# A change to a kernel

A Trainium2 kernel in raw Bass. Each change is traced through the code before it is run; then its result is given, and at the end why.

## The inputs

From the reference program:

~~~python
D_MODEL = 1024
BATCH = 1
SEQ = 512
DEPTH = 2
MEM_LEN = 256
D_FF = 2816
D_CONV = 512
CONV_WIDTH = 31
D_SGU = 512
SGU_GROUPS = 4
SGU_CHUNK = 128
SGU_GROUP_DIM = D_SGU // SGU_GROUPS
NSA_HEADS = 8
NSA_KV_GROUPS = 2
NSA_HEADS_PER_GROUP = NSA_HEADS // NSA_KV_GROUPS
NSA_HEAD_DIM = 64
CMP_LEN = 32
CMP_STRIDE = 16
SEL_BLOCK = 64
TOP_N = 16
WINDOW = 512
Q_BLOCK = 128
X_HEADS = 4
X_HEAD_DIM = 128
N_BRANCHES = 3
NEG_INF = -1e30
FORCE_SCORE = 1e4
EPS = 1e-6
COLS_CONV = 2 * D_CONV
COLS_SGU = 2 * D_SGU
COLS_Q = NSA_HEADS * NSA_HEAD_DIM
COLS_KV = 3 * 2 * NSA_KV_GROUPS * NSA_HEAD_DIM
COLS_NSA_GATE = NSA_HEADS * 3
COLS_MERGE = N_BRANCHES * D_MODEL
IN_COLS = COLS_CONV + COLS_SGU + COLS_Q + COLS_KV + COLS_NSA_GATE + COLS_MERGE
SPLITS = [COLS_CONV,
          COLS_CONV + COLS_SGU,
          COLS_CONV + COLS_SGU + COLS_Q,
          COLS_CONV + COLS_SGU + COLS_Q + COLS_KV,
          COLS_CONV + COLS_SGU + COLS_Q + COLS_KV + COLS_NSA_GATE]
~~~

The reference program's inputs, by name, type and shape:

~~~text
x: float32 [1, 512, 1024]
mem: float32 [1, 256, 1024]
norm_ffn1: float32 [2, 1024]
ffn1_wi: float32 [2, 1024, 5632]
ffn1_wo: float32 [2, 2816, 1024]
norm_mix: float32 [2, 1024]
w_in: float32 [2, 1024, 6424]
conv_w: float32 [2, 31, 512]
conv_b: float32 [2, 512]
conv_ln_g: float32 [2, 512]
conv_ln_b: float32 [2, 512]
conv_out: float32 [2, 512, 1024]
sgu_norm: float32 [2, 512]
sgu_ws: float32 [2, 4, 128, 128]
sgu_b: float32 [2, 4, 128]
sgu_out: float32 [2, 512, 1024]
nsa_q_norm: float32 [2, 64]
nsa_k_norm: float32 [2, 3, 64]
cmp_pe: float32 [2, 2, 32, 64]
cmp_w1: float32 [2, 2, 2048, 64]
cmp_w2: float32 [2, 2, 64, 64]
nsa_out: float32 [2, 512, 1024]
w_out: float32 [2, 1024, 1024]
norm_xattn: float32 [2, 1024]
mem_norm: float32 [2, 1024]
xq: float32 [2, 1024, 512]
xkv: float32 [2, 1024, 1024]
xq_norm: float32 [2, 128]
xk_norm: float32 [2, 128]
xo: float32 [2, 512, 1024]
norm_ffn2: float32 [2, 1024]
ffn2_wi: float32 [2, 1024, 5632]
ffn2_wo: float32 [2, 2816, 1024]
~~~

## The kernel

This version passes the check below. Parts that the changes do not touch are left out, as marked.

~~~python
from contextlib import ExitStack
import concourse.bass as bass
from concourse import mybir
F32 = mybir.dt.float32
F32R = mybir.dt.float32r
BF16 = mybir.dt.bfloat16
ALU = mybir.AluOpType
ACT = mybir.ActivationFunctionType
AX_X = mybir.AxisListType.X
P = 128
EPS = 1e-6
NEG = -1e30
class Signal:
    def __init__(self, ctx, nc, name, per_layer, lead=0):
        self.sem = ctx.enter_context(nc.semaphore(name))
        self.name, self.per_layer, self.lead, self.given = name, per_layer, lead, 0
    def at(self, layer, n):
        return layer * self.per_layer + (self.lead + n)
def trunk(nc, x, mem, norm_ffn1, ffn1_wi, ffn1_wo, norm_mix, w_in, conv_w, conv_b, conv_ln_g,
          conv_ln_b, conv_out, sgu_norm, sgu_ws, sgu_b, sgu_out, nsa_q_norm, nsa_k_norm, cmp_pe,
          cmp_w1, cmp_w2, nsa_out, w_out, norm_xattn, mem_norm, xq, xkv, xq_norm, xk_norm, xo,
          norm_ffn2, ffn2_wi, ffn2_wo, out):
    _, T, D = x.shape
    L = norm_ffn1.shape[0]
    M = mem.shape[1]
    F = ffn1_wo.shape[1]
    CONV_W, DC = conv_w.shape[1:]
    GROUPS, CHUNK = sgu_b.shape[1:]
    DS = sgu_norm.shape[1]
    DH = nsa_q_norm.shape[1]
    XDH = xq_norm.shape[1]
    CMP_LEN = cmp_pe.shape[2]
    HEADS = nsa_out.shape[1] // DH
    KVG = 2
    CMP_STRIDE = CMP_LEN // 2
    NCMP = (T - CMP_LEN) // CMP_STRIDE + 1
    assert T == 512 and D == 1024 and DC == 512 and DS == 512 and CHUNK == P and GROUPS == 4
    assert DH == 64 and HEADS == 8 and XDH == P and M == 256 and F % P == 0 and NCMP == 31
    KD = D // P
    KB = DC // P
    TT = T // P
    FT = F // P
    C_SGU, C_Q = 2 * DC, 2 * DC + 2 * DS
    C_KV = C_Q + HEADS * DH
    C_NG = C_KV + 6 * KVG * DH
    C_MG = C_NG + 3 * HEADS
    PAIRS = HEADS // KVG
    slope = [2.0 ** (-8.0 * (h + 1) / HEADS) for h in range(HEADS)]
    CH = [8, 8, FT - 16]
    FFN = 2 * FT + 3 * KD
    U_MIX = FFN
    U_KV, U_QP = U_MIX, U_MIX + 6
    U_NG = U_QP + 4
    U_CONV = U_NG + 2
    U_SGU = U_CONV + 8
    U_B = U_SGU + 8
    U_A = U_B + 16
    U_C = U_A + 16
    U_WO = U_C + 16
    U_XQ = U_WO + 8
    U_XKV = U_XQ + 4
    U_XO = U_XKV + 8
    U_F2 = U_XO + 8
    U = U_F2 + FFN
    assert U % 4 == 0
    ctx = ExitStack()
    with ctx:
        def sb(name, shape, dt=F32):
            return ctx.enter_context(nc.sbuf_tensor(name, shape, dt))
# ... lines 70 to 78 left out
        convb = sb("convb", [P, 4 * (T + CONV_W - 1) + 4 * T])
        qT = sb("qT", [P, 4, T])
        kT = sb("kT", [P, 2, T])
        VW = DH + 1
        vtok = sb("vtok", [P, 4, 4 * VW])
        KOFF = [sum(T - P * m for m in range(k)) for k in range(TT + 1)]
        prob = sb("prob", [P, 2 * KOFF[TT]])
        att = prob[:, 0:4 * T].rearrange("p (a b t) -> p a b t", a=2, b=2)
        kvc = att[:, 1, :, :]
        tmp3 = sb("tmp3", [P, 3, T])
        nmx = sb("nmx", [P, TT, 3 * HEADS])
        nmH = sb("nmH", [3 * HEADS, T], F32R)
        nmL = sb("nmL", [3 * HEADS, T], F32R)
        rstd = sb("rstd", [P, T])
        rv = sb("rv", [P, T])
        sacc = sb("sacc", [P, T])
        sq = sb("sq", [P, 2, T])
        tb = sb("tb", [P, 2, T])
        tab = sb("tab", [P, T])
        wsT = sb("wsT", [P, 4, P])
        wsn = sb("wsn", [P, 4, P])
        bbc = sb("bbc", [P, 4, P])
        ident = sb("ident", [P, P])
        ones = sb("ones", [P, P])
        bdon = sb("bdon", [P, P])
        tri = sb("tri", [P, P])
        tabc = sb("tabc", [P, 4, NCMP])
        valid = sb("valid", [P, 4])
        eps = sb("eps", [P, 1])
        w2 = sb("w2", [P, 2, DH])
        hc = sb("hc", [P, 2, 32])
        kcn = sb("kcn", [P, 32])
        vcs = sb("vcs", [32, KVG, VW])
        pos = sb("pos", [P, TT])
        cend = sb("cend", [32, 1])
        kbias = sb("kbias", [P, HEADS, TT])
        cbias = sb("cbias", [32, HEADS])
        qbias = sb("qbias", [P, TT, HEADS, 3])
        identB = sb("identB", [P, P], BF16)
        identR = sb("identR", [32, 3 * HEADS], F32R)
        maskT = sb("maskT", [P, P], BF16)
        maskC = sb("maskC", [32, T], BF16)
        gates = sb("gates", [P, TT, 3 * HEADS])
        cs = sb("cs", [P, 8, NCMP])
        ow = sb("ow", [P, 2, 6])
        g8 = sb("g8", [P, 2])
        mst = sb("mst", [P, 2])
        NP_ROWS = 126
        NPAR = NP_ROWS + 4 * CONV_W
        pall = sb("pall", [P, L, NPAR])
        par = sb("par", [P, NPAR])
        TP = T + CONV_W - 1
# ... lines 131 to 144 left out
        kx = kT[:, :, :].rearrange("p a t -> p (a t)").rearrange("p (h m) -> p h m", h=4)
# ... lines 146 to 150 left out
        def merged_tile(h, gx, k):
            return (h if k < 4 else gx)[:, k, :]
        def xnorm_tile(h, gx, k):
            return (gx if k < 4 else h)[:, k, :]
        ctab = convb[:, 0:4 * P].rearrange("p (a c) -> p a c", a=4)
        G_F1, G_MIX, G_X, G_MEM, G_F2 = 0, 8, 16, 24, 32
        P_CB, P_LG, P_LB, P_SG = 40, 44, 48, 52
        P_XQ, P_XK, P_NQ, P_NK, P_PE, P_CW = 56, 57, 58, 59, 62, NP_ROWS
        def col(c, rows=slice(0, P)):
            return par[rows, c:c + 1]
        pg = ctx.enter_context(nc.psum_tensor("pg", [P, 4, T], F32))
        pA = ctx.enter_context(nc.psum_tensor("pA", [P, 4, T], F32))
        pS, pT, pO = pA[:, 0:2, :], pA[:, 2, :], pA[:, 3, :]
        NSTAT = 20
        NSC = HEADS * TT + PAIRS
        ITEMS = 3 * HEADS
        def item(i):
            return i // 6, i // 3 % 2, i % 3
        PAIR_AT = {6 * j + 8: j for j in range(PAIRS - 1)}
# ... lines 170 to 177 left out
        STEP = {key: n for n, key in enumerate(order)}
        NSTEP = len(STEP)
# ... lines 180 to 182 left out
        XSTEP = {key: n for n, key in enumerate(order + [("turn", 2), ("turn", 3)])}
# ... lines 184 to 186 left out
        def sig(name, per_layer, lead=0):
            s = Signal(ctx, nc, name, per_layer, lead)
            signals.append(s)
            return s
# ... lines 191 to 234 left out
        st_mm = sig("st_mm", NSTEP)
        st_out = sig("st_out", NSTEP)
# ... lines 237 to 252 left out
        xst_mm = sig("xst_mm", len(XSTEP))
# ... lines 254 to 260 left out
        consts = ctx.enter_context(nc.semaphore("consts"))
        pro_ld = ctx.enter_context(nc.semaphore("pro_ld"))
        pro_par = ctx.enter_context(nc.semaphore("pro_par"))
        pro_tr = ctx.enter_context(nc.semaphore("pro_tr"))
        pro_cp = ctx.enter_context(nc.semaphore("pro_cp"))
        fin_tr = ctx.enter_context(nc.semaphore("fin_tr"))
        fin_cp = ctx.enter_context(nc.semaphore("fin_cp"))
        stored = ctx.enter_context(nc.semaphore("stored"))
        pconst = ctx.enter_context(nc.semaphore("pconst"))
        def inc(ins, s, n=1):
            s.given += n
            return ins.then_inc(s.sem, n)
        def times(count, *sigs):
            for s in sigs:
                s.given += count
        def wait(eng, s, layer, n):
            eng.wait_ge(s.sem, s.at(layer, n))
        block = ctx.enter_context(nc.Block())
        BR = {"B": 4, "A": 0, "C": 4}
        CT = KB - 1
        B_LAG, A_LAG = 2, 4
        @block.sync
        def _(sp):
# ... lines 284 to 292 left out
            for half in range(2):
                cols = slice(half * DH, (half + 1) * DH)
                for g, at in ((nsa_q_norm.rearrange("l (a c) -> a l c", a=1), P_NQ),
# ... lines 296 to 298 left out
                    n = g.shape[0]
                    sp.dma_start(ctab[at:at + n, 0:L, cols], g).then_inc(pro_par, 16)
            for j in range(4):
                sp.dma_start(ctab[j * CONV_W:(j + 1) * CONV_W, L:2 * L, :],
                             conv_w[:, :, j * P:(j + 1) * P].rearrange("l k c -> k l c"))\
                  .then_inc(pro_par, 16)
            def k_rows(w):
                return w.rearrange("(k p) c -> p k c", p=P)
            def unit(l, u, i, src, kt=KD):
                s = u % 2
                wait(sp, split_l, l, u - 1 + 4 * i)
                half = kt // 2
                for h in (1, 0):
                    inc(sp.dma_start(raw[:, s, h * half:(h + 1) * half, :], src(h, half)),
                        landed[s], 16)
            def cols_of(w, c0):
                def src(h, half):
                    return k_rows(w)[:, h * half:(h + 1) * half, c0:c0 + P]
                return src
            def at_col(w, c0, width=P):
                def src(h, half):
                    return k_rows(w)[:, h * half:(h + 1) * half, bass.ds(c0, width)]
                return src
# ... lines 322 to 338 left out
            with sp.Fori(0, L) as l:
# ... lines 340 to 342 left out
                def load_small(dst, src):
                    inc(sp.dma_start(dst, src), small, 16)
# ... lines 345 to 354 left out
                def pair_cols(j):
                    def src(h, half):
                        return k_rows(win)[:, :, C_Q + (j + 4 * h) * DH:C_Q + (j + 4 * h + 1) * DH]
                    return src
# ... lines 359 to 399 left out
                for u0, w, n, kt in ((U_WO, w_out[l], 8, KD), (U_XQ, xq[l], 4, KD),
                                     (U_XKV, xkv[l], 8, KD), (U_XO, xo[l], 8, 4)):
                    with sp.Fori(0, n // 4) as i:
                        for c in range(4):
                            unit(l, u0 + c, i, at_col(w, i * (4 * P) + c * P), kt)
                    times(32 * 2 * (n // 4 - 1), *landed)
                ffn(l, U_F2, wi2, wo2)
# ... lines 407 to 411 left out
        def _(pool):
            pool.memset(ident[:, :], 0.0)
            pool.memset(ones[:, :], 1.0)
            pool.memset(bdon[:, :], 0.0)
            pool.memset(tri[:, :], 1.0)
            pool.memset(valid[:, :], 1.0)
            pool.memset(eps[:, :], EPS)
            pool.memset(vcs[:, :, :], 1.0)
            pool.memset(tb[:, 0, 0:P], 0.0)
            pool.memset(tb[:, 1, :], 0.0)
            pool.iota(pos[:, :], pattern=[[P, TT]], base=0, channel_multiplier=1,
                      allow_small_or_imprecise_dtypes=True)
            pool.iota(cend[:, :], pattern=[[0, 1]], base=CMP_LEN - 1,
                      channel_multiplier=CMP_STRIDE, allow_small_or_imprecise_dtypes=True)
            pool.iota(tab[:, :], pattern=[[1, T]], base=-(T - P), channel_multiplier=-1,
                      allow_small_or_imprecise_dtypes=True)
            pool.iota(tabc[:, :, :], pattern=[[-P, 4], [CMP_STRIDE, NCMP]], base=CMP_LEN - 1,
                      channel_multiplier=-1, allow_small_or_imprecise_dtypes=True)
            pool.drain().then_inc(pconst, 1)
            pool.wait_ge(pconst, 1)
            pool.memset(bdon[0:DH, 0:DH], 1.0)
            pool.drain().then_inc(pconst, 1)
            pool.wait_ge(pconst, 2)
            pool.memset(bdon[DH:P, DH:P], 1.0)
            pool.drain().then_inc(pconst, 1)
            pool.wait_ge(pconst, 3)
            pool.affine_select(out=ident[:, :], in_=ident[:, :], compare_op=ALU.not_equal, fill=1.0,
                               base=0, pattern=[[-1, P]], channel_multiplier=1)
            pool.affine_select(out=tri[:, :], in_=tri[:, :], compare_op=ALU.is_ge, fill=0.0,
# ... lines 441 to 455 left out
            def low(l, s, i=0):
                wait(pool, split_h, l, s + 1 + 4 * i)
                inc(pool.tensor_tensor(wL[:, s % 4, :, :], raw[:, s % 2, :, :],
                                       wH[:, s % 4, :, :].bitcast(F32), ALU.subtract), split_l)
            def lows(l, first, last):
                with pool.Fori(0, (last - first) // 4) as i:
                    for s in range(4):
                        low(l, first + s, i)
                times(last - first - 4, split_l)
            with pool.Fori(0, L) as l:
                lows(l, 0, U_SGU + 4)
                wait(pool, cin_in, l, 1)
                k, o, term = 0, cacc[:, CT, :], prob[:, 4 * T:5 * T]
                for u in range(U_SGU + 4, U_A):
                    low(l, u)
                    for _ in range(2 if u < U_B + 12 else 1):
                        if k == CONV_W:
                            break
                        w = col(P_CW + CT * CONV_W + k)
                        if k == 0:
                            pool.tensor_scalar(o, cin[:, CT, 0:T], w, col(P_CB + CT), ALU.mult,
                                               ALU.add)
                        else:
# ... lines 479 to 487 left out
        def _(pe):
            mm = pe.matmul
            def unit(l, u, i, kt, rh, rl, n=T, before=None):
                s = u % 4
                wait(pe, split_l, l, u + 1 + 4 * i)
                wait(pe, evac, l, u - 3 + 4 * i)
                o = pg[:, s, 0:n]
                for k in range(kt):
                    if before:
                        before(k)
                    mm(o, wH[:, s, k, :], rh(k), start=(k == 0), stop=False)
                    mm(o, wH[:, s, k, :], rl(k), start=False, stop=False)
                    last = mm(o, wL[:, s, k, :], rh(k), start=False, stop=(k == kt - 1))
                inc(last, unit_mm)
            def stat(l, s, weights, n=T):
                wait(pe, stat_in, l, s + 1)
                inc(mm(pO[:, 0:n], weights[:, :], sacc[:, 0:n], start=True, stop=True), stat_mm)
            gH, gL = (lambda k: gxH[:, k, :]), (lambda k: gxL[:, k, :])
            def norm_ready(l, n):
                def before(k):
                    wait(pe, gx_l, l, KD * n + k + 1)
                return before
# ... lines 510 to 525 left out
                    def hid(k):
                        wait(pe, hid_l, l, f * FT + ft + k + 1)
# ... lines 528 to 532 left out
            def turn(dst, src, k=P):
                return pe.transpose(dst, src, ident[0:k, 0:k])
# ... lines 535 to 550 left out
            with pe.Fori(0, L) as l:
# ... lines 552 to 582 left out
                for g in range(KVG):
                    r = slice(g * DH, (g + 1) * DH)
                    last = mm(pS[0:NCMP, 1 - g, P:P + DH], hc[r, 1, 0:NCMP],
                              w2[r, 1, :], start=True, stop=True)
                inc(last, cmp2)
                unit(l, U_QP, 0, KD, gH, gL)
                stat(l, 4, bdon, NCMP)
                wait(pe, t_free, l, 2)
                wait(pe, evac, l, U_KV + 6)
# ... lines 592 to 594 left out
                for j in range(1, PAIRS):
                    unit(l, U_QP + j, 0, KD, gH, gL)
                    stat(l, 5 + j - 1, bdon)
                for i in range(2):
                    unit(l, U_NG + i, 0, 4, lambda k: gxH[:, 4 * i + k, :],
                         lambda k: gxL[:, 4 * i + k, :])
                    if i == 0:
                        stat(l, 8, bdon)
                unit(l, U_CONV, 0, KD, gH, gL)
                wait(pe, t_free, l, 3)
                wait(pe, ng_sig, l, 1)
                for a in range(TT):
                    last = turn(pT[:, a * P:(a + 1) * P], hb[:, a * P:(a + 1) * P])
                inc(last, ng_tr)
                for j in range(1, 8):
                    unit(l, U_CONV + j, 0, KD, gH, gL)
                for j in range(8):
                    unit(l, U_SGU + j, 0, KD, gH, gL)
                    if j == 5:
                        stat(l, 9, ones)
                def v_turned(c):
                    if c >= 2:
                        wait(pe, sg_cp, l, c - 1)
                    bank = pA[:, 2 + c % 2, :]
                    for g in range(GROUPS):
                        last = turn(bank[:, g * P:(g + 1) * P], vG[:, g, c * P:(c + 1) * P])
                    inc(last, sg_tr)
# ... lines 622 to 634 left out
                def scores(q):
                    j, c, e = scored[q]
                    bank = pA[:, 2 * (q % 2):2 * (q % 2) + 2, :]
                    if q >= 2:
                        wait(pe, s_out, l, q - 1)
                    if c is None:
                        for e in range(KVG):
                            h = slice(e * DH, (e + 1) * DH)
                            for c in range(TT):
                                last = mm(bank[:, e, 32 * c:32 * c + NCMP],
                                          qT[h, j, c * P:(c + 1) * P], kcn[h, 0:NCMP],
                                          start=True, stop=True)
                    else:
                        h, n = slice(e * DH, (e + 1) * DH), (c + 1) * P
                        for b in range(2):
                            last = mm(bank[:, b, 0:n], qT[h, j, c * P:(c + 1) * P], kT[h, b, 0:n],
                                      start=True, stop=True)
                    inc(last, s_mm)
                def branch_unit(u, br, base):
                    if u % 2 == 0:
                        unit(l, u, 0, KD, gH, gL)
                    else:
                        def ready(k):
                            wait(pe, br_l, l, base + k + 1)
                        unit(l, u, 0, KB, lambda k: hH[:, BR[br] + k, :],
                             lambda k: hL[:, BR[br] + k, :],
                             before=ready if u % 16 == (U_B + 1) % 16 else None)
                wait(pe, q_ok, l, 1)
                wait(pe, sg_out, l, TT)
                for q in range(NSC):
                    scores(q)
                    if q % 2 and 0 <= q // 2 - B_LAG < 16:
                        branch_unit(U_B + q // 2 - B_LAG, "B", 0)
                def free(key):
                    n = STEP[key]
                    if n >= 2:
                        wait(pe, st_out, l, n - 1)
                    return pA[:, n % 2, :]
                def all_of(col, m):
                    one = identR[0:3 * HEADS, col:col + 1]
                    return bass.AP(tensor=one.tensor, offset=one.offset, ap=[one.ap[0], [0, m]])
                def step(i, kt):
                    j, e, b = item(i)
                    r = slice(e * DH, (e + 1) * DH)
                    cols = slice(kt * P, T)
                    n = T - kt * P
                    bank = free((i, kt))
                    col_ = 3 * (j + 4 * e) + b
                    mm(bank[:, 0:n], all_of(col_, P), nmH[:, cols], start=True, stop=False)
                    if b == 0:
                        m = NCMP
                        mm(bank[0:m, 0:n], kcn[r, 0:m], qT[r, j, cols], start=False, stop=False)
                        mm(bank[0:m, 0:n], identB[0:m, 0:m], maskC[0:m, :], start=False,
                           stop=False)
                    else:
                        mm(bank[:, 0:n], kT[r, b - 1, kt * P:(kt + 1) * P], qT[r, j, cols],
                           start=False, stop=False)
                        mm(bank[:, 0:P], identB[:, :], maskT[:, :], start=False, stop=False)
                    inc(mm(bank[:, 0:n], all_of(col_, P), nmL[:, cols], start=False, stop=True),
                        st_mm)
                def values(i):
                    j, e, b = item(i)
                    if b == 0 and i:
                        wait(pe, o_out, l, i // 3)
                    wait(pe, st_out, l, STEP[i, 0 if b == 0 else TT - 1] + 1)
                    p0 = (i % 2) * KOFF[TT]
                    for qt in range(TT):
                        at = (qt % 2 * 3 + b) * VW
                        o = pA[:, 2 + qt // 2, at:at + VW]
                        if b == 0:
                            last = mm(o, prob[0:NCMP, p0 + qt * P:p0 + (qt + 1) * P],
                                      vcs[0:NCMP, e, :], start=True, stop=True)
                        else:
                            for kt in range(qt + 1):
                                at = p0 + KOFF[kt] + (qt - kt) * P
                                last = mm(o, prob[:, at:at + P], vt[:, kt, 2 * (b - 1) + e, :],
                                          start=(kt == 0), stop=(kt == qt))
                    inc(last, pv)
                def pair_turned(j):
                    wait(pe, o_in, l, 2 * j + 2)
                    bank = free(("pair", j))
                    for c in range(TT):
                        last = turn(bank[:, c * P:(c + 1) * P], o8[:, c, :])
                    inc(last, st_mm)
# ... lines 719 to 744 left out
                    def c_ready(k):
                        wait(pe, br_l, l, 8 + k + 1)
                    unit(l, U_C + 2 * m + 1, 0, KB, lambda k: hH[:, BR["C"] + k, :],
                         lambda k: hL[:, BR["C"] + k, :], before=c_ready if m == 0 else None)
                def m_ready(k):
                    wait(pe, m_l, l, k + 1)
# ... lines 751 to 761 left out
                for j in range(4):
# ... lines 763 to 767 left out
                    if j >= 1:
                        stat(l, 11 + j, ones)
                def x_scores(h):
                    for half in range(2):
                        n = 2 * h + half
                        if n >= 2:
                            wait(pe, xs_out, l, n - 1)
                        for c in range(2):
                            at = (2 * half + c) * P
                            last = mm(pS[:, half, c * M:(c + 1) * M], qT[:, h, at:at + P],
                                      kx[:, h, :], start=True, stop=True)
                        inc(last, xs_mm)
                def mem_ready(k):
                    wait(pe, mem_l, l, k // 2 + 1)
                XSTAT = {0: 15, 1: 16, 3: 17, 5: 18}
                for h in range(8):
                    unit(l, U_XKV + h, 0, KD, lambda k: memH[:, k, :], lambda k: memL[:, k, :], n=M,
                         before=mem_ready if h == 0 else None)
                    if h in XSTAT:
                        stat(l, XSTAT[h], ones)
                    if h >= 6:
                        i = h - 6
# ... lines 790 to 802 left out
                def x_free(key):
                    n = XSTEP[key]
                    if n >= 2:
                        wait(pe, xst_out, l, n - 1)
                    return pA[:, n % 2, :]
                def x_values(h):
                    wait(pe, xst_out, l, XSTEP[h, 1] + 1)
                    if h >= 1:
                        wait(pe, xo_out, l, h)
                    for c in range(TT):
                        at = c % 2 * (XDH + 1)
                        for a in range(2):
                            p0 = (h % 2 * 2 + a) * T + c * P
                            last = mm(pA[:, 2 + c // 2, at:at + XDH + 1], prob[:, p0:p0 + P],
                                      vx[:, a, h, :], start=(a == 0), stop=(a == 1))
                    inc(last, xpv)
                def x_turned(h):
                    wait(pe, xo_out, l, h + 1)
                    bank = x_free(("turn", h))
                    for c in range(TT):
                        last = turn(bank[:, c * P:(c + 1) * P], o8[:, c, :])
                    inc(last, xst_mm)
                wait(pe, xs_out, l, 8)
                bank = x_free("nm")
                for c in range(TT):
                    last = turn(bank[0:3 * HEADS, c * P:(c + 1) * P], nmx[:, c, :])
                inc(last, xst_mm)
                wait(pe, xv_cp, l, 2)
                wait(pe, xnm_l, l, 1)
                for h in range(4):
                    for a in range(2):
                        bank = x_free((h, a))
                        mm(bank, all_of(h, P), nmH[:, :], start=True, stop=False)
                        mm(bank, kx[:, h, a * P:(a + 1) * P], qT[:, h, :], start=False, stop=False)
                        inc(mm(bank, all_of(h, P), nmL[:, :], start=False, stop=True), xst_mm)
                    if h >= 2:
                        x_turned(h - 2)
                    if h >= 1:
                        x_values(h - 1)
                x_turned(2)
                x_values(3)
                x_turned(3)
                def xo_ready(k):
                    wait(pe, xo_l, l, k + 1)
# ... lines 847 to 861 left out
        def _(act):
            made = [0]
            def copy(o, i, **kw):
                return act.activation(o, i, ACT.Copy, **kw)
            def split(l, u, i=0):
                s = u % 2
                act.wait_ge(landed[s].sem, l * landed[s].per_layer + i * 64 + 32 * (u // 2 + 1))
                wait(act, unit_mm, l, u - 3 + 4 * i)
                inc(copy(wH[:, u % 4, :, :], raw[:, s, :, :]), split_h)
            def ahead(l, u, i=0):
                if u + 3 < U:
                    assert made[0] == u + 3
                    made[0] += 1
                    split(l, u + 3, i)
            def gx_tile(k):
                return gxH[:, k, :]
            def norm(l, n, gain, dst, u0):
                for k in range(KD):
                    if u0 is not None:
                        ahead(l, u0 + k)
                    wait(act, evac, l, 0 if u0 is None else u0 + k + 1)
                    inc(copy(dst(k), xT[:, k, :], scale=col(gain + k)), gx_h)
                    wait(act, sq_used, l, KD * n + k - 1)
                    inc(act.activation(sq[:, k % 2, :], xT[:, k, :], ACT.Square), sq_done)
            def root(l, s, dst, scale, n=T):
                wait(act, stat_mm, l, s + 1 if s < 10 else s - 1)
                inc(act.activation(dst[:, 0:n], pO[:, 0:n], ACT.Sqrt, bias=eps[:, 0:1],
                                   scale=scale), stat_rt)
# ... lines 890 to 912 left out
            with act.Fori(0, L) as l:
# ... lines 914 to 921 left out
                ahead(l, U_KV + 1)
                root(l, 1, rstd, 1.0 / D)
                ahead(l, U_KV + 2)
                ahead(l, U_KV + 3)
                root(l, 2, rv, 1.0 / DH)
                wait(act, cmp1, l, 1)
                inc(act.activation(hc[:, :, 0:NCMP],
                                   pS[:, 0, 0:64].rearrange("p (i n) -> p i n", i=2)[:, :, 0:NCMP],
                                   ACT.Silu), cmp_act)
                ahead(l, U_KV + 4)
                ahead(l, U_KV + 5)
                root(l, 3, rv, 1.0 / DH)
                ahead(l, U_QP)
                root(l, 4, rv, 1.0 / DH, NCMP)
                for j in range(1, PAIRS):
                    ahead(l, U_QP + j)
                    root(l, 5 + j - 1, rv, 1.0 / DH)
                ahead(l, U_NG)
                root(l, 8, rv, 1.0 / DH)
                ahead(l, U_NG + 1)
                wait(act, ng_in, l, 1)
                inc(act.activation(hb, sr, ACT.Sigmoid), ng_sig)
                for j in range(4):
                    ahead(l, U_CONV + 2 * j)
                    ahead(l, U_CONV + 2 * j + 1)
                    wait(act, evac, l, U_CONV + 2 * j + 2)
                    inc(act.activation(sil, tb[:, 1, :], ACT.Sigmoid), conv_sig)
                for j in range(8):
                    ahead(l, U_SGU + j)
                    wait(act, evac, l, U_SGU + j + 1)
                    dst = vG[:, j, :] if j < 4 else uG[:, j - 4, :]
                    inc(act.activation(dst, tb[:, j % 2, :], ACT.Gelu_apprx_tanh), gelu)
                    if j == 5:
                        root(l, 9, rv, 1.0 / DS)
                for c in range(TT):
                    wait(act, sg_tr, l, c + 1)
# ... lines 958 to 963 left out
                def merge_gate(u):
                    wait(act, evac, l, u + 1)
                    inc(act.activation(sr, tb[:, 0, :], ACT.Sigmoid), mg_sig)
# ... lines 967 to 970 left out
                def taken(key):
                    wait(act, st_mm, l, STEP[key] + 1)
                    return pA[:, STEP[key] % 2, :]
                def pair_out(j):
                    bank = taken(("pair", j))
                    copy(qT[:, j, :], bank)
                    inc(copy(hH[:, BR["C"] + j, :], bank), st_out)
# ... lines 978 to 1013 left out
                def merged_high(m):
                    if m == 4:
                        wait(act, unit_mm, l, U_C + 15)
                    wait(act, m_in, l, m + 1)
                    inc(copy(merged_tile(hH, gxH, m), mrg[:, m, :]), m_h)
# ... lines 1019 to 1035 left out
                for i in range(4):
                    wait(act, mem_tr, l, i + 1)
                    for k in range(2):
                        kk = 2 * i + k
                        last = copy(memH[:, kk, :], pA[:, i, k * M:(k + 1) * M],
                                    scale=col(G_MEM + kk))
                    inc(last, mem_h)
                for j in range(4):
                    ahead(l, U_XQ + j)
                    if j >= 1:
                        root(l, 11 + j, rstd if j == 1 else rv, 1.0 / (D if j == 1 else XDH))
                for h in range(8):
                    ahead(l, U_XKV + h)
                    if h in (0, 1, 3, 5):
                        root(l, {0: 15, 1: 16, 3: 17, 5: 18}[h], rv, 1.0 / XDH)
                def x_taken(key):
                    wait(act, xst_mm, l, XSTEP[key] + 1)
                    return pA[:, XSTEP[key] % 2, :]
                def x_out(h):
                    bank = x_taken(("turn", h))
                    copy(qT[:, h, :], bank)
                    inc(copy(hH[:, h, :], bank), xst_out)
                inc(copy(nmH[:, :], x_taken("nm")[0:3 * HEADS, :]), xst_out)
                for h in range(4):
                    if h >= 2:
# ... lines 1061 to 1072 left out
        def _(dve):
            TTt, TS, STT = dve.tensor_tensor, dve.tensor_scalar, dve.scalar_tensor_tensor
            def ready(l, u, i=0):
                wait(dve, unit_mm, l, u + 1 + 4 * i)
                return pg[:, u % 4, :]
            def scaled(dst, l, u, by=None):
                bank = ready(l, u)
                return inc(TTt(dst, bank, rstd[:, :] if by is None else by, ALU.mult), evac)
            def stat_given(s):
                inc(dve.drain(), stat_in)
            def root_of(l, s, dst, n=T):
                wait(dve, stat_rt, l, s + 1 if s < 10 else s - 1)
                dve.reciprocal(dst[:, 0:n], dst[:, 0:n])
                dve.drain()
            def norm(l, n, dH, dL, gain, update):
                def low(k):
                    wait(dve, gx_h, l, KD * n + k + 1)
                    inc(STT(dL(k), xT[:, k, :], col(gain + k), dH(k).bitcast(F32),
                            ALU.mult, ALU.subtract), gx_l)
                def add(k):
                    if k:
                        dve.drain()
                    wait(dve, sq_done, l, KD * n + k + 1)
                    if k == 0:
                        inc(dve.tensor_copy(sacc[:, :], sq[:, 0, :]), sq_used)
                    else:
                        inc(TTt(sacc[:, :], sacc[:, :], sq[:, k % 2, :], ALU.add), sq_used)
# ... lines 1100 to 1110 left out
            def gx_high(k):
                return gxH[:, k, :]
            def gx_low(k):
                return gxL[:, k, :]
            def residual(l, u, by):
                def update(k):
                    bank = ready(l, u + k)
                    inc(STT(xT[:, k, :], bank, by, xT[:, k, :], ALU.mult, ALU.add), evac)
                return update
            def ffn(l, u, f, last_norm):
                ft = 0
                for ch, n in enumerate(CH):
# ... lines 1123 to 1140 left out
                    u += 2 * n
                    if ch == len(CH) - 1 and last_norm:
                        norm(l, *last_norm, residual(l, u, 0.5))
                    else:
# ... lines 1145 to 1152 left out
            for l in range(L):
                dve.tensor_copy(pall[:, l, 0:NP_ROWS], pT[:, l * P:l * P + NP_ROWS])
                dve.tensor_copy(pall[:, l, NP_ROWS:NPAR],
                                pT[:, (2 + l) * P:(2 + l) * P + 4 * CONV_W])
            dve.wait_ge(consts, 1)
            dve.tensor_copy(identB[:, :], ident[:, :])
            dve.tensor_copy(identR[0:3 * HEADS, :], ident[0:3 * HEADS, 0:3 * HEADS])
            dve.tensor_copy(maskT[:, :], tb[:, 0, 0:P])
            dve.tensor_copy(maskC[:, :], tb[0:32, 1, :])
            for h in range(HEADS):
                TS(kbias[:, h, :], pos[:, :], slope[h], None, ALU.mult)
                TS(cbias[:, h:h + 1], cend[:, :], slope[h], None, ALU.mult)
                for b in range(3):
# ... lines 1166 to 1168 left out
            with dve.Fori(0, L) as l:
                inc(dve.tensor_copy(par[:, :], pall[:, bass.ds(l, 1), :]
                                    .rearrange("p a c -> p (a c)")), par_in)
                dve.drain()
                TS(g8[:, 0:1], col(P_NQ), float(DH) ** -0.5, None, ALU.mult)
                TS(g8[:, 1:2], col(P_XQ), float(XDH) ** -0.5, None, ALU.mult)
                norm(l, 0, gx_high, gx_low, G_F1, None)
                root_of(l, 0, rstd)
# ... lines 1177 to 1190 left out
                def squares(src, n=T):
                    dve.drain()
                    TTt(sacc[:, 0:n], src, src, ALU.mult)
                    stat_given(None)
                def normed(l, s, x_, g, n=T):
                    root_of(l, s, rv, n)
                    return STT(x_, x_, g, rv[:, 0:n], ALU.mult, ALU.mult)
# ... lines 1198 to 1228 left out
                NG = 3 * HEADS
# ... lines 1230 to 1235 left out
                def conv(count, tiles=CT):
                    while count and min(taps[:tiles]) < CONV_W:
                        for j in range(tiles):
                            k, o = taps[j], cacc[:, j, :]
                            if k == CONV_W or not count:
                                continue
                            w = col(P_CW + j * CONV_W + k)
                            if k == 0:
                                TS(o, cin[:, j, 0:T], w, col(P_CB + j), ALU.mult, ALU.add)
                            else:
                                STT(o, cin[:, j, k:k + T], w, o, ALU.mult, ALU.add)
                            taps[j] += 1
                            count -= 1
                        dve.drain()
# ... lines 1250 to 1298 left out
                def unit_max(q):
                    j, c, e = scored[q]
                    bank = pA[:, 2 * (q % 2):2 * (q % 2) + 2, :]
                    wait(dve, s_mm, l, q + 1)
                    if c is None:
                        for e in range(KVG):
                            src = bank[:, e, 0:P].rearrange("p (c n) -> p c n", c=4)
                            last = STT(cs[:, 4 * e:4 * e + 4, :], tabc[:, :, :], slope[j + 4 * e],
                                       src[:, :, 0:NCMP], ALU.mult, ALU.add)
                        inc(last, s_out)
                        dve.drain()
                        for e in range(KVG):
                            dve.tensor_reduce(nmx[:, :, 3 * (j + 4 * e)],
                                              cs[:, 4 * e:4 * e + 4, :], AX_X, ALU.max,
                                              negate=True)
                        return
                    n, h = (c + 1) * P, j + 4 * e
                    t = tab[:, T - n:T]
                    t = bass.AP(tensor=t.tensor, offset=t.offset, ap=[t.ap[0], [0, 2], [1, n]])
                    a = att[:, q % 2, :, 0:n]
                    inc(STT(a, t, slope[h], bank[:, :, 0:n], ALU.mult, ALU.add), s_out)
                    dve.drain()
                    dve.tensor_reduce(nmx[:, c, 3 * h + 1:3 * h + 3], a, AX_X, ALU.max,
                                      negate=True)
                def branch_unit(u, add):
                    if u % 2 == 0:
                        scaled(tb[:, 0, :], l, u)
                        return
                    m = (u - U_B) % 16 // 2
                    wait(dve, mg_sig, l, (u - U_B) // 2 + 1)
                    if add:
                        scaled(hb, l, u, by=sr)
                        dve.drain()
                        TTt(mrg[:, m, :], mrg[:, m, :], hb, ALU.add)
                    else:
                        scaled(mrg[:, m, :], l, u, by=sr)
                for q in range(NSC):
                    unit_max(q)
                    if q == 1:
                        for k in range(KB):
                            wait(dve, br_h, l, k + 1)
                            inc(TTt(hL[:, BR["B"] + k, :], uG[:, k, :],
                                    hH[:, BR["B"] + k, :].bitcast(F32), ALU.subtract), br_l)
                    if q % 2 and 0 <= q // 2 - B_LAG < 16:
                        branch_unit(U_B + q // 2 - B_LAG, False)
                    if q % 2 == 0:
                        conv(3)
                conv(CT * CONV_W)
                dve.drain()
                inc(TTt(nmx[:, :, :], nmx[:, :, :],
                        qbias[:, :, :, :].rearrange("p c h b -> p c (h b)"), ALU.add), nm_in)
                wait(dve, conv_in, l, 1)
                TTt(sacc[:, :], cacc[:, 0, :], cacc[:, 1, :], ALU.add)
                dve.drain()
                for k in (2, 3):
                    TTt(sacc[:, :], sacc[:, :], cacc[:, k, :], ALU.add)
                    dve.drain()
                stat_given(None)
                wait(dve, st_out, l, STEP["nm"] + 1)
                inc(TTt(nmL[:, :], pA[0:3 * HEADS, STEP["nm"] % 2, :], nmH[:, :].bitcast(F32),
                        ALU.subtract), nm_l)
                wait(dve, st_out, l, STEP["mean"] + 1)
# ... lines 1361 to 1375 left out
                def outputs(n):
# ... lines 1377 to 1393 left out
                    if e == 0 and j >= 1:
                        wait(dve, st_mm, l, STEP["pair", j - 1] + 1)
                    inc(dve.tensor_reduce(o8[:, :, e * DH:(e + 1) * DH],
                                          oprod.rearrange("p (c b d) -> p c d b", c=TT, b=3),
                                          AX_X, ALU.add), o_in)
                def pair_low(j):
                    wait(dve, st_out, l, STEP["pair", j] + 1)
                    inc(TTt(hL[:, BR["C"] + j, :], qT[:, j, :],
                            hH[:, BR["C"] + j, :].bitcast(F32), ALU.subtract), br_l)
# ... lines 1403 to 1415 left out
                def merged_low(m):
                    wait(dve, m_h, l, m + 1)
                    inc(TTt(merged_tile(hL, gxL, m), mrg[:, m, :],
                            merged_tile(hH, gxH, m).bitcast(F32), ALU.subtract), m_l)
                def memory_low(i):
                    bank = pA[:, i, :]
                    wait(dve, mem_h, l, i + 1)
                    for k in range(2):
                        kk = 2 * i + k
                        last = STT(memL[:, kk, :], bank[:, k * M:(k + 1) * M], col(G_MEM + kk),
                                   memH[:, kk, :].bitcast(F32), ALU.mult, ALU.subtract)
                    inc(last, mem_l)
# ... lines 1428 to 1455 left out
                def x_max(h):
                    for half in range(2):
                        wait(dve, xs_mm, l, 2 * h + half + 1)
                        inc(dve.tensor_reduce(nmx[:, 2 * half:2 * half + 2, h],
                                              pS[:, half, :].rearrange("p (c m) -> p c m", c=2),
                                              AX_X, ALU.max, negate=True), xs_out)
# ... lines 1462 to 1486 left out
                def x_low(h):
                    wait(dve, xst_out, l, XSTEP["turn", h] + 1)
                    inc(TTt(hL[:, h, :], qT[:, h, :], hH[:, h, :].bitcast(F32), ALU.subtract),
                        xo_l)
# ... lines 1491 to 1515 left out
_INS = ['x', 'mem', 'norm_ffn1', 'ffn1_wi', 'ffn1_wo', 'norm_mix', 'w_in', 'conv_w', 'conv_b',
# ... lines 1517 to 1519 left out
def kernel(**inputs):
# ... lines 1521 to 1526 left out
    for name in _INS:
        a = np.ascontiguousarray(inputs[name])
        arrays[f"in_{name}"] = a
        args.append(nc.dram_tensor(f"in_{name}", a.shape, mybir.dt.from_np(a.dtype),
                                   kind="ExternalInput").ap())
    shape = arrays["in_x"].shape
    args.append(nc.dram_tensor("out_y", shape, F32, kind="ExternalOutput").ap())
# ... lines 1534 to 1537 left out
~~~

## The check

Each version is built for the chip and then run in the instruction-level simulator with its race detector on. The run must end, and the outputs must be finite and agree with the reference within bounds. A version can fail by a data race, a semaphore race, a deadlock, NaN or inf, wrong values, a read of memory that it has not written, or a refusal by the build. The simulator fills memory that was never written with NaN and refuses most reads of bytes that still belong to an earlier tile.

## Change 1, to the kernel above

~~~diff
--- before.py
+++ after.py
@@ -87,8 +87,8 @@
         kvc = att[:, 1, :, :]
         tmp3 = sb("tmp3", [P, 3, T])
         nmx = sb("nmx", [P, TT, 3 * HEADS])
-        nmH = sb("nmH", [3 * HEADS, T], F32R)
-        nmL = sb("nmL", [3 * HEADS, T], F32R)
+        nmHL = sb("nmHL", [2 * 32, T], F32R)
+        nmH, nmL = nmHL[0:3 * HEADS, :], nmHL[32:32 + 3 * HEADS, :]
         rstd = sb("rstd", [P, T])
         rv = sb("rv", [P, T])
         sacc = sb("sacc", [P, T])
@@ -107,7 +107,7 @@
         eps = sb("eps", [P, 1])
         w2 = sb("w2", [P, 2, DH])
         hc = sb("hc", [P, 2, 32])
-        kcn = sb("kcn", [P, 32])
+        kcn = sb("kcn", [P, P])
         vcs = sb("vcs", [32, KVG, VW])
         pos = sb("pos", [P, TT])
         cend = sb("cend", [32, 1])
@@ -115,7 +115,7 @@
         cbias = sb("cbias", [32, HEADS])
         qbias = sb("qbias", [P, TT, HEADS, 3])
         identB = sb("identB", [P, P], BF16)
-        identR = sb("identR", [32, 3 * HEADS], F32R)
+        identR = sb("identR", [2 * 32, 3 * HEADS], F32R)
         maskT = sb("maskT", [P, P], BF16)
         maskC = sb("maskC", [32, T], BF16)
         gates = sb("gates", [P, TT, 3 * HEADS])
@@ -417,6 +417,8 @@
             pool.memset(valid[:, :], 1.0)
             pool.memset(eps[:, :], EPS)
             pool.memset(vcs[:, :, :], 1.0)
+            pool.memset(kcn[:, :], 0.0)
+            pool.memset(sacc[:, :], 0.0)
             pool.memset(tb[:, 0, 0:P], 0.0)
             pool.memset(tb[:, 1, :], 0.0)
             pool.iota(pos[:, :], pattern=[[P, TT]], base=0, channel_multiplier=1,
@@ -468,7 +470,7 @@
                 k, o, term = 0, cacc[:, CT, :], prob[:, 4 * T:5 * T]
                 for u in range(U_SGU + 4, U_A):
                     low(l, u)
-                    for _ in range(2 if u < U_B + 12 else 1):
+                    for _ in range(2 if U_B <= u < U_B + 11 else 1):
                         if k == CONV_W:
                             break
                         w = col(P_CW + CT * CONV_W + k)
@@ -598,8 +600,7 @@
                 for i in range(2):
                     unit(l, U_NG + i, 0, 4, lambda k: gxH[:, 4 * i + k, :],
                          lambda k: gxL[:, 4 * i + k, :])
-                    if i == 0:
-                        stat(l, 8, bdon)
+                stat(l, 8, bdon)
                 unit(l, U_CONV, 0, KD, gH, gL)
                 wait(pe, t_free, l, 3)
                 wait(pe, ng_sig, l, 1)
@@ -659,11 +660,12 @@
                         unit(l, u, 0, KB, lambda k: hH[:, BR[br] + k, :],
                              lambda k: hL[:, BR[br] + k, :],
                              before=ready if u % 16 == (U_B + 1) % 16 else None)
+                branch_unit(U_B, "B", 0)
                 wait(pe, q_ok, l, 1)
                 wait(pe, sg_out, l, TT)
                 for q in range(NSC):
                     scores(q)
-                    if q % 2 and 0 <= q // 2 - B_LAG < 16:
+                    if q % 2 and 1 <= q // 2 - B_LAG < 16:
                         branch_unit(U_B + q // 2 - B_LAG, "B", 0)
                 def free(key):
                     n = STEP[key]
@@ -671,7 +673,7 @@
                         wait(pe, st_out, l, n - 1)
                     return pA[:, n % 2, :]
                 def all_of(col, m):
-                    one = identR[0:3 * HEADS, col:col + 1]
+                    one = identR[:, col:col + 1]
                     return bass.AP(tensor=one.tensor, offset=one.offset, ap=[one.ap[0], [0, m]])
                 def step(i, kt):
                     j, e, b = item(i)
@@ -680,18 +682,17 @@
                     n = T - kt * P
                     bank = free((i, kt))
                     col_ = 3 * (j + 4 * e) + b
-                    mm(bank[:, 0:n], all_of(col_, P), nmH[:, cols], start=True, stop=False)
+                    mm(bank[:, 0:n], all_of(col_, P), nmHL[:, cols], start=True, stop=False)
                     if b == 0:
                         m = NCMP
-                        mm(bank[0:m, 0:n], kcn[r, 0:m], qT[r, j, cols], start=False, stop=False)
                         mm(bank[0:m, 0:n], identB[0:m, 0:m], maskC[0:m, :], start=False,
                            stop=False)
+                        last = mm(bank[:, 0:n], kcn[r, :], qT[r, j, cols], start=False, stop=True)
                     else:
-                        mm(bank[:, 0:n], kT[r, b - 1, kt * P:(kt + 1) * P], qT[r, j, cols],
-                           start=False, stop=False)
                         mm(bank[:, 0:P], identB[:, :], maskT[:, :], start=False, stop=False)
-                    inc(mm(bank[:, 0:n], all_of(col_, P), nmL[:, cols], start=False, stop=True),
-                        st_mm)
+                        last = mm(bank[:, 0:n], kT[r, b - 1, kt * P:(kt + 1) * P],
+                                  qT[r, j, cols], start=False, stop=True)
+                    inc(last, st_mm)
                 def values(i):
                     j, e, b = item(i)
                     if b == 0 and i:
@@ -779,7 +780,7 @@
                         inc(last, xs_mm)
                 def mem_ready(k):
                     wait(pe, mem_l, l, k // 2 + 1)
-                XSTAT = {0: 15, 1: 16, 3: 17, 5: 18}
+                XSTAT = {1: 15, 2: 16, 4: 17, 6: 18}
                 for h in range(8):
                     unit(l, U_XKV + h, 0, KD, lambda k: memH[:, k, :], lambda k: memL[:, k, :], n=M,
                          before=mem_ready if h == 0 else None)
@@ -832,9 +833,9 @@
                 for h in range(4):
                     for a in range(2):
                         bank = x_free((h, a))
-                        mm(bank, all_of(h, P), nmH[:, :], start=True, stop=False)
-                        mm(bank, kx[:, h, a * P:(a + 1) * P], qT[:, h, :], start=False, stop=False)
-                        inc(mm(bank, all_of(h, P), nmL[:, :], start=False, stop=True), xst_mm)
+                        mm(bank, all_of(h, P), nmHL[:, :], start=True, stop=False)
+                        inc(mm(bank, kx[:, h, a * P:(a + 1) * P], qT[:, h, :], start=False,
+                               stop=True), xst_mm)
                     if h >= 2:
                         x_turned(h - 2)
                     if h >= 1:
@@ -937,8 +938,8 @@
                     ahead(l, U_QP + j)
                     root(l, 5 + j - 1, rv, 1.0 / DH)
                 ahead(l, U_NG)
+                ahead(l, U_NG + 1)
                 root(l, 8, rv, 1.0 / DH)
-                ahead(l, U_NG + 1)
                 wait(act, ng_in, l, 1)
                 inc(act.activation(hb, sr, ACT.Sigmoid), ng_sig)
                 for j in range(4):
@@ -1046,8 +1047,8 @@
                         root(l, 11 + j, rstd if j == 1 else rv, 1.0 / (D if j == 1 else XDH))
                 for h in range(8):
                     ahead(l, U_XKV + h)
-                    if h in (0, 1, 3, 5):
-                        root(l, {0: 15, 1: 16, 3: 17, 5: 18}[h], rv, 1.0 / XDH)
+                    if h in (1, 2, 4, 6):
+                        root(l, {1: 15, 2: 16, 4: 17, 6: 18}[h], rv, 1.0 / XDH)
                 def x_taken(key):
                     wait(act, xst_mm, l, XSTEP[key] + 1)
                     return pA[:, XSTEP[key] % 2, :]
@@ -1156,7 +1157,11 @@
                                 pT[:, (2 + l) * P:(2 + l) * P + 4 * CONV_W])
             dve.wait_ge(consts, 1)
             dve.tensor_copy(identB[:, :], ident[:, :])
-            dve.tensor_copy(identR[0:3 * HEADS, :], ident[0:3 * HEADS, 0:3 * HEADS])
+            dve.tensor_copy(nmHL[:, :], sacc[0:64, :])
+            dve.tensor_copy(identR[:, :], sacc[0:64, 0:3 * HEADS])
+            dve.drain()
+            for r in (0, 32):
+                dve.tensor_copy(identR[r:r + 3 * HEADS, :], ident[r:r + 3 * HEADS, r:r + 3 * HEADS])
             dve.tensor_copy(maskT[:, :], tb[:, 0, 0:P])
             dve.tensor_copy(maskC[:, :], tb[0:32, 1, :])
             for h in range(HEADS):
@@ -1332,6 +1337,7 @@
                         TTt(mrg[:, m, :], mrg[:, m, :], hb, ALU.add)
                     else:
                         scaled(mrg[:, m, :], l, u, by=sr)
+                branch_unit(U_B, False)
                 for q in range(NSC):
                     unit_max(q)
                     if q == 1:
@@ -1339,7 +1345,7 @@
                             wait(dve, br_h, l, k + 1)
                             inc(TTt(hL[:, BR["B"] + k, :], uG[:, k, :],
                                     hH[:, BR["B"] + k, :].bitcast(F32), ALU.subtract), br_l)
-                    if q % 2 and 0 <= q // 2 - B_LAG < 16:
+                    if q % 2 and 1 <= q // 2 - B_LAG < 16:
                         branch_unit(U_B + q // 2 - B_LAG, False)
                     if q % 2 == 0:
                         conv(3)
~~~

### Trace

1. Hunks in order.
   - `nmH`, `nmL` become partitions 0–23 and 32–55 of one `nmHL` [64, T].
   - `kcn` widens to [P, P]; `identR` becomes [64, 24].
   - Pool gains memsets of `kcn` and `sacc`, and spreads its conv taps differently.
   - PE issues `stat(l, 8, bdon)` after both NG units.
   - PE issues `branch_unit(U_B)` before the `q_ok`/`sg_out` waits.
   - `all_of` spans 64 rows; `step` merges two bias matmuls and reorders.
   - `XSTAT` moves to trips 1, 2, 4, 6; the x scores lose one matmul.
   - ACT swaps root 8 with `ahead(U_NG + 1)` and shifts the x roots.
   - DVE zeroes `nmHL` and `identR`, writes two identity blocks, and takes `branch_unit(U_B)` before its score loop.

2. Space: two [24, T] tiles cost 2048 B each per partition and one is gone; `kcn` adds 384 B. The total falls.

3. Who writes rows 24–31 and 56–63 of `nmHL`, read by every K=64 bias matmul? Pool does `pool.memset(sacc[:, :], 0.0)` before its first drain. DVE passes `dve.wait_ge(consts, 1)`, then `dve.tensor_copy(nmHL[:, :], sacc[0:64, :])`. All 64 rows hold zero, and later writes touch only the two 24-row bands. `identR` is zeroed the same way; a `dve.drain()` separates that from the blocks. For r = 32, `ident[32:56, 32:56]` is a 24×24 identity, landing on rows 32–55. Column `col_` thus selects row `col_` and row 32 + `col_`: high plus low, the old sum. No NaN enters.

4. Is the new `nmL` output legal? DVE subtracts SBUF `nmH` (partition 0) from PSUM rows 0–23 into partitions 32–55. It has one SBUF input and one PSUM input, so the two-SBUF-input hazard cannot arise, and 32 is a quadrant start. `nmH[:, :]` slices an access pattern, as `kvc` already does with `att`.

5. Does the first matmul now read `nmL` before it is written? In the old `step`, its first and third matmuls read the two halves with only `free(...)`, a bank wait, beforehand. DVE alone writes `nmL`, announcing it with `nm_l`. The exact PE wait is left out. No wait on that signal occurs between the old matmuls, so moving the low read within the same call crosses none. On the x path, `wait(pe, xnm_l, l, 1)` is printed before the loop.

6. `step` for b = 0: the opener starts 128 rows × 512 columns; the mask adds to rows 0–30; `kcn[r, :]` ends on all 128 rows. Columns from 31 of `kcn` hold zero from Pool's memset unless a DVE write reaches them, so they cannot be unwritten. For item 3 (e = 1), the opener uses array rows 0–63 and the last matmul rows 64–127, into one bank. The Trainium skill's PSUM page warns of different row tiles of one tiling mode writing a bank together. Between these two sits the mask matmul, K=31 or K=128, a different tiling mode, and the MATMULs complete in program order by its TensorE page. In the x loop the second matmul spans 128 rows. Increment counts stay one per step.

7. Tap count: U_B = 96, U_SGU = 88, U_A = 112. Trips 92–95 give one tap each (4), 96–106 two each (22), 107–111 one each (5): 31 = `CONV_W`. The last falls after `low(111)`. The old count reached 31 at 107. Could DVE hang on `conv_in`? DVE reaches it after branch unit 111, which itself needs `split_l` for 111; Pool then has only that one tap left. The scratch `prob[:, 4 * T:5 * T]` is columns 2048–2559, overwritten by exponentials only once scores exist, after `nm_l`; that increment follows DVE's printed `conv_in` wait. Pool's completion increment itself is left out.

8. Early `branch_unit(U_B)`: 96 is even, so PE runs `unit(l, 96, 0, KD, gH, gL)` with no `br_l` wait. It needs `split_l` 97 and `evac` 93. ACT splits 96 in `ahead(93)`, inside the SGU loop; Pool's `low(96)` follows four taps dependent on `cin_in`. SGU evacuations supply 93. Later units run 97 through 111 as q goes 7 to 35: the sequence is unchanged.

9. DVE then writes `tb[:, 0, :]` early. Might ACT's gelu of SGU unit 6 still be reading it? PE waits `sg_out` TT before score 0. Multiplying `uG` is a two-tensor operation on DVE and must come before the score loop, or score 0 could never be awaited there. Its exact lines are left out; consuming `uG[:, 3, :]` requires ACT's eighth gelu, which follows the seventh in a strict FIFO. ACT's gate write to `sr` can come earlier, after `evac` 97; aliases of `sr` are left out and nothing printed shows a conflict. The next `tb[:, 0, :]` write, unit 98, follows unit 97's `mg_sig` wait.

10. NG order: PE runs 78, 79, then stat 8. Unit 79 needs evac 76, meaning units through 75, evacuated well before stat 8's squares of pair 3. ACT's `ahead(79)` splits 82 after `unit_mm` 79, meaning unit 78 done. Root 8 then follows. No party waits on stat 8 to permit unit 79.

11. `XSTAT` delay: a unit XKV+h needs units through XKV+h−4 evacuated. Stat 15 after h=1 needs XQ1; stat 16 after h=2 needs XQ2; both feed earlier squares. Stats 17 and 18 are 512 wide with M=256, so they cover two K units each: 0–1 and 2–3. NSTAT = 20 leaves no room for four K statistics. After h=4, evac of XKV0 is needed; after h=6, evac of XKV2; each is itself an input to that statistic, hence cannot wait on its root. ACT's `ahead(XKV+6)` asks for unit XKV5 only. PE and ACT use the same keys in the same order, so `stat_mm` counts agree. The h ≥ 6 block comes after the stat in the same trip; its body is left out.

12. Forecast: the bias, tap and statistic rewrites close. The riskiest new access is DVE's early `tb[:, 0, :]` write, closed as far as printed lines show by `wait(pe, sg_out, l, TT)` forcing DVE's use of `uG` first. A hidden alias of `sr` is the residual risk; the expected result is a pass.

Verdict before the run: it passes the check (chance of passing: 82 in 100).

### Result

The version failed with a data race.

~~~text
PsumBankConflict: PSUM bank conflict (core 0): PE WRITE(pA) and the earlier PE WRITE(pA) both use PSUM bank 4, partitions 0-31, and nothing orders them: the earlier instruction is PE instruction #2890 and engine PE is only synchronized with PE instructions through #2878. PSUM collision: two Tensor Engine matmuls from different row tiles (stationary operands at SBUF partitions 0 and 64, tiling mode 64x128) write the same PSUM bank quadrant (partitions 0-127 and 0-127) without ordering. The PE array runs different row tiles of one tiling mode concurrently; on trn2 this is NRT error 1004 (PSUM_COLLISION) at 4 or more fp32 columns per matmul and silently wrong sums at 1-2 columns.
Prior Instruction I-5446 :  PE Matmult wait:S[st_out]>=R[PE_tmp_5443] out=[dt.float32@pA_set:[[2048, 128], [1, 512]]] in=[dt.float32r@nmHL_set:[[512, 64], [1, 512]], dt.float32r@identR_set+12:[[24, 64], [0, 128]]] start_tensor_calc=True stop_tensor_calc=False tile_size=(64, 128) tile_position=(0, 0) 
Current Instruction I-5448 :  PE Matmult out=[dt.float32@pA_set:[[2048, 128], [1, 512]]] in=[dt.float32@qT_set+131072:[[2048, 64], [1, 512]], dt.float32@kcn_set+8192:[[128, 64], [1, 128]]] start_tensor_calc=False stop_tensor_calc=True tile_size=(64, 128) tile_position=(64, 0)  update:S[st_mm]++1
~~~

## Trying a fix

The message names two matmuls of `step` for b = 0, e = 1. I-5446, the opener, has 64 rows of `identR` and `nmHL` at position (0, 0). I-5448, `kcn[r, :]` with `r` on partitions 64 to 127, has position (64, 0). Both have tile size (64, 128) and write one whole bank. The old opener had 24 rows, so it was in another mode. The change's 64-row `nmHL`, `identR` and `all_of`, together with `kcn[r, :]` widened to 128 columns, made the modes equal. Step 6 dismissed this because a mask matmul lies between; the check takes that as no ordering. The b = 1 and b = 2 openers with e = 1 have the same pairing against `kT[r, ...]`. The opener needs a mode with no second row tile: 128 rows, the added ones zero. Widening the two tensors cures every branch and keeps the merged matmul, whereas a semaphore would need a new count.

~~~diff
--- before.py
+++ after.py
@@ -88,5 +88,5 @@
         tmp3 = sb("tmp3", [P, 3, T])
         nmx = sb("nmx", [P, TT, 3 * HEADS])
-        nmHL = sb("nmHL", [2 * 32, T], F32R)
+        nmHL = sb("nmHL", [P, T], F32R)
         nmH, nmL = nmHL[0:3 * HEADS, :], nmHL[32:32 + 3 * HEADS, :]
         rstd = sb("rstd", [P, T])
@@ -116,5 +116,5 @@
         qbias = sb("qbias", [P, TT, HEADS, 3])
         identB = sb("identB", [P, P], BF16)
-        identR = sb("identR", [2 * 32, 3 * HEADS], F32R)
+        identR = sb("identR", [P, 3 * HEADS], F32R)
         maskT = sb("maskT", [P, P], BF16)
         maskC = sb("maskC", [32, T], BF16)
@@ -1158,6 +1158,6 @@
             dve.wait_ge(consts, 1)
             dve.tensor_copy(identB[:, :], ident[:, :])
-            dve.tensor_copy(nmHL[:, :], sacc[0:64, :])
-            dve.tensor_copy(identR[:, :], sacc[0:64, 0:3 * HEADS])
+            dve.tensor_copy(nmHL[:, :], sacc[:, :])
+            dve.tensor_copy(identR[:, :], sacc[:, 0:3 * HEADS])
             dve.drain()
             for r in (0, 32):
~~~

All openers in `step` and in the x loop now span 128 rows, while `kcn` and `kT` keep 64-row tiles, so no two row tiles of one mode meet in a bank. Pool zeroes all of `sacc`, so rows 56 to 127 add zero and hold no NaN. Bytes per partition and semaphore counts stay the same. The remaining risk is a second fault behind the first, in the later x statistics or in a left-out use of the widened tensors. Chance of passing: 84 in 100.

The patched version passed the check.

The run confirms that 128-row openers remove the reported pair and that no second fault stood behind it. The patched version was not run on a chip. The patch cures the fault: it adds no wait and keeps the merged matmul, giving up only the 64-row form of the opener. The zeroed rows and the b = 1 and b = 2 pairs passed within the same run, not in tests of their own. The failing run named only a b = 0 pair, so whether the check would also report the others, with a 128-row mask matmul between, is not shown. The claim that no two row tiles of one mode meet in a bank holds within one `step`: steps with e = 0 and e = 1 do use the same banks in turn, and the `st_out` wait in `free` orders them. No printed place is left to mend.

## Why change 1 failed

The rule is in the message and the Trainium skill's PSUM page: two TensorE writes from different row tiles of one tiling mode must not meet in one bank and quadrant unless something orders them. Before the change the 24-row bias matmuls fit a 32-row tile, another mode than the 64-row `kcn` or `kT` matmul between them.

The page measured error 1004 for such pairs at 4 or more fp32 columns, so a run on the chip may end with that error. Here a mask matmul is issued in between, and that form was not run on a chip.

The trace in hindsight. Step 6 reached the exact pair and closed it with the mask matmul's "different tiling mode" and "the MATMULs complete in program order". Neither was shown to order the two writes. The same TensorE page describes row tiles running concurrently with starts about 4 ns apart, so completion order does not prevent overlap, and the PSUM page demands software synchronization between row tiles. Comparing tile shapes before and after the change, with the row position for e=1, would have shown the fault.

Step 5 also miscounts: in the old `step` the two bias matmuls were first and fourth, not first and third; third holds only in the x loop. Its conclusion is unaffected. Step 12's "The bias, tap and statistic rewrites close" is false for the bias rewrite. The residual risk in step 12, an alias of `sr`, is not the reported fault, and the early `branch_unit(U_B)` lines stand in the patched version, which passed.

To carry over. When a change alters how many rows a matmul contracts over, recompute tile size and row position for every matmul writing that bank. Two different row tiles of one mode that write one bank and quadrant with no wait between them can still fail this check when a matmul of another shape is issued between them.
